# A change to a kernel

A Trainium2 kernel in raw Bass. Each change is traced through the code before it is run; then its result is given, and at the end why.

## The inputs

From the reference program:

~~~python
D_MODEL = 1024
BATCH = 1
SEQ = 256
DEPTH = 2
GRID_W = 64
CTX_LEN = 256
EPS = 1e-6
MLA_HEADS = 8
Q_LORA = 256
KV_LORA = 128
QK_NOPE = 64
QK_ROPE = 32
V_HEAD = 64
QK_HEAD = QK_NOPE + QK_ROPE
ROPE_BASE = 10000.0
Q_BLOCK = 128
FNET_GROUPS = 4
FNET_GROUP_DIM = 64
FNET_C = FNET_GROUPS * FNET_GROUP_DIM
CONV_C = 256
CONV_W = 31
N_BRANCH = 3
PEER_HEADS = 8
N_KEYS = 128
N_EXPERTS = N_KEYS * N_KEYS
D_KEY = 128
PEER_TOPK = 16
PEER_CHUNK = 128
KV_IN = KV_LORA + QK_ROPE
REST_SPLITS = [Q_LORA, Q_LORA + FNET_C, Q_LORA + FNET_C + 2 * CONV_C]
IN_COLS = KV_IN + Q_LORA + FNET_C + 2 * CONV_C + N_BRANCH * D_MODEL
HEAD_DIM = 64
N_HEADS = D_MODEL // HEAD_DIM
SWA_Q_HEADS = N_HEADS // 2
SWA_KV_HEADS = max(1, SWA_Q_HEADS // 4)
MOBA_HEADS = N_HEADS - SWA_Q_HEADS
SWA_WIDTH = SWA_Q_HEADS * HEAD_DIM
SWA_KV_WIDTH = SWA_KV_HEADS * HEAD_DIM
MOBA_WIDTH = MOBA_HEADS * HEAD_DIM
MIX_WIDTH = SWA_WIDTH + MOBA_WIDTH
SWA_WINDOW = 128
SWA_BLOCK = 128
MOBA_BLOCK = 256
def setup_inputs(seed=0):
    out = dict(first_inputs(seed))
    for name, value in second_inputs(seed + 1).items():
        if name != "x":
            out[name + "_2"] = value
    return out
def setup_inputs(seed=0):
    import zlib
    import numpy as np
    out = dict(_drawn_inputs(seed))
    spreads = {}
    factors = {'ctx': 3.669,
     'g_norm1': 6.839,
     'g_ckv': 8.0,
     'g_cq': 8.0,
     'g_qn': 8.0,
     'g_kn': 8.0,
     'b_dw': 6.181,
     'g_cln': 8.0,
     'b_cln': 8.0,
     'g_norm2': 4.405,
     'ada_b_2': 8.919,
     'mix_b_in_2': 20.298,
     'attn_sinks_2': 18.407,
     'group_gain_2': 22.096,
     'norm_pre_2': 6.517,
     'norm_post_2': 7.055}
    for name, (base, spread) in spreads.items():
        noise = np.random.default_rng([zlib.crc32(name.encode()), seed]).standard_normal(out[name].shape)
        drawn = base * np.exp(spread * noise) if base else spread * noise
        out[name] = __import__('jax').numpy.asarray(drawn.astype(out[name].dtype))
    for name, factor in factors.items():
        out[name] = (out[name] * factor).astype(out[name].dtype)
    return out
~~~

## The kernel

This version passes the check below. Parts that the changes do not touch are left out, as marked.

~~~python
import math
from collections import deque
from contextlib import contextmanager
import concourse.bass as bass
import numpy as np
from concourse import mybir
F32 = mybir.dt.float32
U32 = mybir.dt.uint32
ALU = mybir.AluOpType
ACT = mybir.ActivationFunctionType
AX = mybir.AxisListType.X
P = 128
D = 1024
KD = D // P
S = 256
# ... lines 16 to 34 left out
DFF = 2816
FCH = 256
# ... lines 37 to 40 left out
EARLY = 24
LATE_W = 384
# ... lines 43 to 47 left out
        self.sem, self.n = sem, 0
# ... lines 49 to 64 left out
class Program:
# ... lines 66 to 110 left out
        self.psc = nc.psum_tensor("ps", [P, 8, 512], F32)
        self.ps = self.psc.__enter__()
# ... lines 113 to 121 left out
        self.both = sb("both", [P, 2])
# ... lines 123 to 130 left out
        nc, a, ps, mod, xT, ident = self.nc, self.a, self.ps, self.mod, self.xT, self.ident
        cond, raw, wide, both = self.cond, self.condraw, self.wide, self.both
# ... lines 133 to 204 left out
        nc, ps, xT, mod, mT = self.nc, self.ps, self.xT, self.mod, self.qT
# ... lines 206 to 288 left out
        nc, ps, a, xT, hT = self.nc, self.ps, self.a, self.xT, self.hT
# ... lines 290 to 857 left out
        nc, ps, hT, branch = self.nc, self.ps, self.hT, self.branch
# ... lines 859 to 953 left out
        nc, ps, hT, branch, xT, mod = self.nc, self.ps, self.hT, self.branch, self.xT, self.mod
# ... lines 955 to 1182 left out
        nc, ps, a, hT = self.nc, self.ps, self.a, self.hT
# ... lines 1184 to 1336 left out
        nc, ps, a, ident, wring = self.nc, self.ps, self.a, self.ident, self.wring
# ... lines 1338 to 1689 left out
    def experts(self, l, weights):
        tiles = 2
        nc, ps, a, ident = self.nc, self.ps, self.a, self.ident
# ... lines 1693 to 1703 left out
        PARTS = [(0, slice(0, 1)), (0, slice(1, 2)), (0, slice(2, 4)), (0, slice(4, 8)), (1, slice(0, 8))]
# ... lines 1705 to 2061 left out
    def second_block(self):
        nc, ps, a, ones, ident, cond = self.nc, self.ps, self.a, self.ones, self.ident, self.cond
# ... lines 2064 to 2067 left out
        NCH, PARTS = DFF // FCH, (72 - EARLY) * P // LATE_W
# ... lines 2069 to 2094 left out
        def nth(F, j):
            return sum(ffn_slot(f, i) == ffn_slot(F, j) for f in range(F + 1) for i in range(NCH) if f < F or i <= j)
# ... lines 2097 to 2112 left out
        def split(F, j):
            return F * (NCH - 1) + j - 1
# ... lines 2115 to 2128 left out
        names = ("colsd", "biasd", "gated", "rowsd", "wgu0", "wgu1", "wd0", "wd1", "wm0", "wm1", "wmk", "wod", "m0", "m1", "weighted",
                 "gu", "silu", "hid", "down", "yfull", "ysq", "sum1", "root1", "xd", "xsq", "sum2", "root2", "inv2", "ha", "hb", "hfull",
# ... lines 2131 to 2133 left out
        with self.phase(*names) as (
                block, colsd, biasd, gated, rowsd, wgu0, wgu1, wd0, wd1, wm0, wm1, wmk, wod, m0, m1, weighted,
                gu, silu, hid, down, yfull, ysq, sum1, root1, xd, xsq, sum2, root2, inv2, ha, hb, hfull,
# ... lines 2137 to 2141 left out
            def _(sp):
# ... lines 2143 to 2149 left out
                def load_ffn(F):
                    l, f = divmod(F, 2)
                    wg, wu, wd = (a[n][l, f] for n in ("ffn_w_gate", "ffn_w_up", "ffn_w_down"))
                    def gate_and_up(j):
                        s = ffn_slot(F, j)
                        if j >= 2:
                            sp.wait_ge(gu.sem, 2 * NCH * F + 2 * (j - 1))
                        elif F == 2:
                            sp.wait_ge(gu.sem, 2 * NCH * F - 2 * (1 - j))
# ... lines 2159 to 2164 left out
                    def down_rows(j):
                        s = ffn_slot(F, j)
                        if j >= 2:
                            sp.wait_ge(down.sem, (NCH - 1) * F + j - 1)
                        elif F == 2:
                            sp.wait_ge(*((down.sem, (NCH - 1) * F) if j == 0 else (yfull.sem, 12)))
# ... lines 2171 to 2175 left out
                        if j == 3 and F == 2:
                            load_gates(3)
                    for j in range(2):
                        gate_and_up(j)
                        down_rows(j)
                    for j in range(2, NCH):
                        gate_and_up(j)
                        if j > 2:
                            down_rows(j - 1)
                    down_rows(NCH - 1)
                def load_mixer(l):
                    w_all = a["mix_w_in"][l].rearrange("(k p) n -> p k n", p=P)
                    def load(u, sig):
                        sp.dma_start(proj_slot(l, u), w_all[:, :, at[u]:at[u] + W[u]]).then_inc(sig.sem, 16)
                    for u in range(2):
                        sp.wait_ge(gu.sem, 2 * NCH * (2 * l + 1) - 2 * (1 - u))
                        load(u, wm[mix_slot(l, u)])
                    sp.wait_ge(down.sem, (NCH - 1) * (2 * l + 1))
                    load(3, wmk)
                    sp.wait_ge(full.sem, 17 * l + last_of[0])
                    load(2, wm[mix_slot(l, 2)])
                    sp.wait_ge(full.sem, 17 * l + last_of[1])
                    sp.wait_ge(yfull.sem, 4 * (3 * l + 1))
                    load(4, wm[mix_slot(l, 4)])
                    load_gates(3 * l + 1)
                    sp.wait_ge(full.sem, 17 * (l + 1))
                    for h in range(2):
                        sp.dma_start(wo[:, 4 * h:4 * h + 4], a["mix_w_out"][l, 512 * h:512 * (h + 1), :].rearrange("(k p) n -> p k n", p=P)).then_inc(
                            wod.sem, 16)
                    load_gates(3 * l + 2)
                for l in range(2):
                    sp.dma_start(cols_of[l][:], a["cols_second"][l]).then_inc(colsd.sem, 16)
                load_gates(0)
                load_rows(0)
                for l in range(2):
                    load_ffn(2 * l)
                    load_mixer(l)
                    load_ffn(2 * l + 1)
                for i in range(4):
                    t, c = divmod(i, 2)
                    sp.wait_ge(xd.sem, 4 * 6 + i + 1)
                    sp.dma_start(out[t * P:(t + 1) * P, c * 512:(c + 1) * 512], x2[:, t, c * 512:(c + 1) * 512]).then_inc(stored.sem, 16)
                sp.wait_ge(stored.sem, 64)
            @block.gpsimd
            def _(pool):
                for l in range(2):
                    pool.wait_ge(weighted.sem, KD * PARTS * (l + 1))
                    pool.memset(kbd, 0.0).then_inc(zeroed.sem, 1)
            @block.tensor
            def _(pe):
                mm = nc.tensor.matmul
                def turn_h(E):
                    for t in range(2):
                        for g in range(2):
                            pe.wait_ge((ha, hb)[g].sem, 2 * E + t + 1)
                            for k in range(4):
                                m = nc.tensor.transpose(ps[:, 2 * g + t, k * P:(k + 1) * P],
                                                        yc[:, t, (4 * g + k) * P:(4 * g + k + 1) * P], ident[:])
                            m.then_inc(hfull.sem, 1)
                def wait_h(E, k):
                    pe.wait_ge((outa, outb)[k // 4].sem, 4 * E + k % 4 + 1)
                def gate_up(F):
                    s = ffn_slot(F, 0)
                    pe.wait_ge(wgu[s].sem, 32 * nth(F, 0))
                    for i, k in enumerate(KORDER):
                        wait_h(3 * (F // 2) + 2 * (F % 2), k)
                        for n in range(2):
                            for q in range(2):
                                m = mm(ps[:, 6 + n, q * S:(q + 1) * S], up_slot(s, q)[:, k, n * P:(n + 1) * P], hT[:, k, 0:S],
                                       start=i == 0 and q == 0, stop=i == KD - 1, skip_group_check=True)
                            if i == KD - 1:
                                m.then_inc(gu.sem, 1)
                def split_gate_up(F, j):
                    s, n = ffn_slot(F, j), split(F, j)
                    low, high = up_slot(s, 0), up_slot(s, 1)
                    def product(bank, left, right, first):
                        for k in range(4):
                            m = mm(ps[:, bank, 0:S], left(k), right(k), start=first and k == 0, stop=k == 3, skip_group_check=True)
                        return m
                    if j == 1:
# ... lines 2256 to 2263 stand in the diff
                        pe.wait_ge(hid.sem, 2 * NCH * F + 2)
                    product(6, lambda k: combined_k(0, k), lambda k: sums[:, 0, k, :], True).then_inc(prods.sem, 1)
                    pe.wait_ge(tsum.sem, 4 * n + 3)
                    pe.wait_ge(hid.sem, 2 * NCH * F + 2 * j)
                    product(7, lambda k: combined_k(2, k), lambda k: high[:, k, :], True).then_inc(prods.sem, 1)
                    pe.wait_ge(kept.sem, n + 1)
                    product(4, lambda k: hT[:, 4 + k, 0:P], lambda k: low[:, 4 + k, :], False).then_inc(prods.sem, 1)
                    pe.wait_ge(took.sem, 2 * n + 1)
                    product(6, lambda k: combined_k(3, k), lambda k: high[:, 4 + k, :], False).then_inc(prods.sem, 1)
                    pe.wait_ge(took.sem, 2 * n + 2)
                    pe.wait_ge(tsum.sem, 4 * n + 4)
                    product(7, lambda k: hT[:, 4 + k, P:2 * P], lambda k: sums[:, 2, k, :], False).then_inc(gu.sem, 2)
                def turn_hidden(F, j):
                    pe.wait_ge(hidtok.sem, 2 * split(F, j) + 2)
                    for t, x in enumerate((first_of, low_of)):
                        for n in range(2):
                            m = nc.tensor.transpose(ps[:, 7, n * S + t * P:n * S + (t + 1) * P], x[:, n * P:(n + 1) * P], ident[:])
                    m.then_inc(turnedh.sem, 1)
                def down_(F, j):
                    s = ffn_slot(F, j)
                    pe.wait_ge(wdn[s].sem, 16 * nth(F, j))
                    pe.wait_ge(hid.sem, 2 * NCH * F + 2 * j + 2)
                    for t in range(2):
                        for c in range(2):
                            for k in range(2):
                                m = mm(bank(t, c), hff[:, j % 2, k, t * P:(t + 1) * P], down_slot(s)[:, k, c * 512:(c + 1) * 512],
                                       start=j == 0 and k == 0, stop=j == NCH - 1 and k == 1)
                            if j == NCH - 1:
                                m.then_inc(yfull.sem, 1)
                    if j < NCH - 1:
                        m.then_inc(down.sem, 1)
                def gate_row(b, X, c):
                    n = (GATE_AT[X % 3] * P) + c * 512
                    mm(ps[:, b, :], ones[:], lsum[:, n:n + 512], start=True, stop=True).then_inc(rowfull.sem, 1)
                def columns():
                    for i, n in enumerate((*range(8, 16), *range(24, 40))):
                        m = mm(ps[:, 6, 2 * i:2 * i + 2], lsum[:, n * P:(n + 1) * P], ones[:, 0:2], start=True, stop=True)
                    m.then_inc(colfull.sem, 1)
                def feed_forward(F):
                    l, f = divmod(F, 2)
                    gate_up(F)
# ... lines 2305 to 2311 stand in the diff
                            gate_row(4 + c, 3 * l, c)
                    down_(F, NCH - 1)
                def projection(l):
                    E = 3 * l + 1
                    pe.wait_ge(wm[mix_slot(l, 0)].sem, 16 * nth_mix(l, 0))
                    for i, k in enumerate(KORDER):
                        wait_h(E, k)
                        for n in range(4):
                            m = mm(ps[:, 4 + n, 0:S], proj_slot(l, 0)[:, k, n * P:(n + 1) * P], hT[:, k, 0:S], start=i == 0, stop=i == KD - 1)
                            if i == KD - 1:
                                m.then_inc(full.sem, 1)
                    for j, (u, n) in enumerate(tiles):
                        if u == 0:
                            continue
                        if u == 3:
                            pe.wait_ge(wmk.sem, 16 * (l + 1))
                        elif n == 0:
                            pe.wait_ge(wm[mix_slot(l, u)].sem, 16 * nth_mix(l, u))
                        if j >= 8:
                            pe.wait_ge(outd.sem, 17 * l + j - 7)
                        for k in range(KD):
                            m = mm(ps[:, (j + 4) % 8, 0:S], proj_slot(l, u)[:, k, n * P:(n + 1) * P], hT[:, k, 0:S], start=k == 0, stop=k == KD - 1)
                        m.then_inc(full.sem, 1)
                def project_v(l, g):
                    t, c = divmod(g, 2)
                    if g == 0:
                        pe.wait_ge(wm[mix_slot(l, 4)].sem, 16 * nth_mix(l, 4))
                    pe.wait_ge(outd.sem, 17 * l + (7, 8, NFM + 1, NFM + 2)[g])
                    for k in range(KD):
                        m = mm(ps[:, 2 + c, 0:VW // 2], hT[:, k, t * P:(t + 1) * P],
                               proj_slot(l, 4)[:, k, c * (VW // 2):(c + 1) * (VW // 2)], start=k == 0, stop=k == KD - 1)
                    m.then_inc(full.sem, 1)
                def attention(l):
                    def scores(i):
                        t, j = divmod(i, NP)
                        nk = P * (t + 1)
                        if i >= 2:
                            pe.wait_ge(scd.sem, 16 * l + i - 1)
                        k = kbd[:, 0 if j < 4 else j - 3, :].rearrange("p (c n) -> p c n", c=2)[:, :, 0:nk]
                        mm(ps[:, 4 + i % 2, 0:2 * nk], qt[:, j, t * P:(t + 1) * P], k, start=True, stop=True).then_inc(sfull.sem, 1)
                    def turn(i):
                        blocks = 2 * (i // NP + 1)
                        pe.wait_ge(eready.sem, 32 * l + 2 * i + 2)
                        if i >= 2:
                            pe.wait_ge(tcopied.sem, 16 * l + i - 1)
                        for b in range(blocks):
                            m = nc.tensor.transpose(ps[:, 6 + i % 2, b * P:(b + 1) * P], pr[:, i % 2, b * P:(b + 1) * P], ident[:])
                        m.then_inc(tfull.sem, 1)
                    def values(i):
                        t, j = divmod(i, NP)
                        pe.wait_ge(tcopied.sem, 16 * l + i + 1)
                        for c, h in enumerate(heads_of(j)):
                            vo = (h // 4) * HD if h < HA else HKV * HD + (h - HA) * HD
                            for b in range(t + 1):
                                m = mm(ps[:, 2 * t + h // HA, (h % HA) * HD:(h % HA + 1) * HD], pt[:, i % 2, (c * (t + 1) + b) * P:(c * (t + 1) + b + 1) * P],
                                       vt[:, b, vo:vo + HD], start=b == 0, stop=b == t)
                        m.then_inc(ofull.sem, 1)
                    def turn_y(t):
                        pe.wait_ge(ynd.sem, 2 * (2 * l + t + 1))
                        for g in range(2):
                            for k in range(4):
                                m = nc.tensor.transpose(ps[:, 2 * t + g, k * P:(k + 1) * P], ytok[:, (4 * g + k) * P:(4 * g + k + 1) * P], ident[:])
                            m.then_inc(ytfull.sem, 1)
                    def project(t, first, last):
                        for i in range(first, last):
                            c, k = divmod(i, KD)
                            if i == 0:
                                pe.wait_ge(wod.sem, 32 * (l + 1))
                                pe.wait_ge(ytd.sem, 2 * (2 * l + t + 1))
                            m = mm(bank(t, c), hT[:, k, S + t * P:S + (t + 1) * P], wo[:, k, c * 512:(c + 1) * 512], start=k == 0, stop=k == KD - 1)
                            if k == KD - 1:
                                m.then_inc(yfull.sem, 1)
                    project_v(l, 0)
                    pe.wait_ge(outd.sem, 17 * l + NFM)
                    for i in range(2 * NP + 3):
                        if i < 2 * NP:
                            scores(i)
                        if 2 <= i <= 2 * NP + 1:
                            turn(i - 2)
                        if i < 3:
# ... lines 2392 to 2429 left out
            def _(act):
# ... lines 2431 to 2483 left out
                def feed_forward(F):
                    l, f = divmod(F, 2)
                    for n in range(2):
                        act.wait_ge(gu.sem, 2 * NCH * F + n + 1)
                        run(sgf[:, 0, n, :], ps[:, 6 + n, 0:S], ACT.Silu).then_inc(silu.sem, 1)
                    for j in range(1, NCH):
# ... lines 2490 to 2495 left out
                        run(sgf[:, j % 2, 0, :], ps[:, 4, 0:S], ACT.Silu).then_inc(silu.sem, 1)
                        act.wait_ge(leftd.sem, n + 1)
                        run(sgf[:, j % 2, 1, :], left_of, ACT.Silu).then_inc(silu.sem, 1)
# ... lines 2499 to 2551 left out
            def _(dve):
# ... lines 2553 to 2643 left out
                def feed_forward(F):
# ... lines 2645 to 2658 left out
                    for n in range(2):
                        dve.wait_ge(silu.sem, 2 * NCH * F + n + 1)
                        v.tensor_tensor(hff[:, 0, n, :], sgf[:, 0, n, :], ps[:, 6 + n, S:2 * S], ALU.mult).then_inc(hid.sem, 1)
                    for j in range(1, NCH):
# ... lines 2663 to 2670 left out
                        if j + 1 < NCH:
# ... lines 2672 to 2674 left out
                        dve.wait_ge(silu.sem, 2 * NCH * F + 2 * j + 1)
                        done(dve, v.tensor_tensor(first_of, sgf[:, j % 2, 0, :], first_of, ALU.mult), hidtok)
                        dve.wait_ge(gu.sem, 2 * NCH * F + 2 * j + 2)
                        done(dve, v.tensor_tensor(left_of, ps[:, 7, 0:S], base_of, ALU.add), leftd)
                        if j + 1 < NCH:
                            last_sum(F, j + 1)
                        dve.wait_ge(silu.sem, 2 * NCH * F + 2 * j + 2)
# ... lines 2682 to 2907 left out
~~~

## The check

Each version is built for the chip and then run in the instruction-level simulator with its race detector on. The run must end, and the outputs must be finite and agree with the reference within bounds. A version can fail by a data race, a semaphore race, a deadlock, NaN or inf, wrong values, a read of memory that it has not written, or a refusal by the build. The simulator fills memory that was never written with NaN and refuses most reads of bytes that still belong to an earlier tile.

## Change 1, to the kernel above

~~~diff
--- before.py
+++ after.py
@@ -2256,8 +2256,12 @@
                         if F % 2:
                             pe.wait_ge(coefd.sem, 3 * (F // 2) + 3)
                         pe.wait_ge(combd.sem, 4 * (F + 1))
+                    else:
+                        pe.wait_ge(silu.sem, 2 * NCH * F + 2 * j - 1)
                     pe.wait_ge(wgu[s].sem, 32 * nth(F, j))
                     product(4, lambda k: hT[:, k, 0:P], lambda k: low[:, k, :], True).then_inc(prods.sem, 1)
+                    if j > 1:
+                        turn_hidden(F, j - 1)
                     pe.wait_ge(tsum.sem, 4 * n + 2)
                     product(5, lambda k: combined_k(1, k), lambda k: sums[:, 1, k, :], True).then_inc(prods.sem, 1)
                     if j == 1:
@@ -2305,7 +2309,7 @@
                     for j in range(1, NCH):
                         split_gate_up(F, j)
                         down_(F, j - 1)
-                        turn_hidden(F, j)
+                    turn_hidden(F, NCH - 1)
                     if f == 0:
                         pe.wait_ge(weighted.sem, KD * PARTS * (l + 1))
                         for c in range(2):
~~~

### Trace

1. Hunk 1, in `split_gate_up`: an `else` (j > 1) waits `silu.sem >= 2*NCH*F + 2*j - 1` ahead of the first bank 4 product. For j > 1, `turn_hidden(F, j - 1)` now follows that product; it waits on `hidtok`, reads `first_of` and `low_of`, writes bank 7 and increments `turnedh`. Hunk 2, in `feed_forward`: the per-j `turn_hidden(F, j)` goes, and one `turn_hidden(F, NCH - 1)` follows the loop.

2. Count of turns. NCH = 2816/256 = 11. Before, turns ran for j = 1..10. Now chunks 2..10 issue turns 1..9 and the tail issues turn 10. With F = 0, `split(0, j) = j - 1`, so the `hidtok` thresholds stay 2, 4, ..., 20. `turnedh` still rises ten times per F, in the same order.

3. What moved on the tensor queue? Old: down(j-2), turn(j-1), product4(j), product5(j). New: down(j-2), product4(j), turn(j-1), product5(j). Only the first bank 4 product crosses the turn. Products on banks 5, 6 and 7 still follow the `hidtok` wait.

4. Does product4(j) overwrite bank 4 too early? It loses the cover of `hidtok`. The reader of the finished bank is `run(sgf[:, j % 2, 0, :], ps[:, 4, 0:S], ACT.Silu).then_inc(silu.sem, 1)`. Chunk 0 gives two increments per F, so for chunk j-1 this is increment 2(j-1)+1 = 2j-1. At F=0: j=2 waits 3, j=6 waits 11, j=10 waits 19. At F=1, j=2 it is 22+3 = 25. The wait matches the reader exactly. The earlier bank 4 reader, the one behind `kept`, finished before the second accumulation, because `pe.wait_ge(kept.sem, n + 1)` stands there. Chunk 1 follows chunk 0, which used banks 6 and 7, and its path is unchanged.

5. Could the early `prods` increment let `base_of` be overwritten while chunk j-1 still reads it? The read is `v.tensor_tensor(left_of, ps[:, 7, 0:S], base_of, ALU.add)` with `leftd`. The keeper's line is left out; reading PSUM, it must be on ScalarE or VectorE. On ScalarE, chunk j-1 passes `act.wait_ge(leftd.sem, n + 1)` before the loop reaches chunk j. On VectorE, the add goes through `done` in chunk j-1, before anything of chunk j in the loop. Either placement orders the read first, as far as the printed loops show.

6. Do `first_of` and `low_of` survive until turn(j-1)? New values of `low_of` need later products of chunk j, which the tensor queue issues after the turn, and the Trainium skill states that matmuls start and complete in program order. Only product4(j) is available early, and its copy has to leave `first_of` and `low_of` alone until the turn has read them. The exact destination line is left out.

7. Bank 7. Turn(j-1) writes all 512 columns after `hidtok >= 2*split+2`; the second token follows the silu of `left_of`, which follows `leftd`, the bank 7 read. Product 7 of chunk j waits `hid.sem >= 2*NCH*F + 2*j`, the evacuation of turn(j-1). For j=2 that is 4, for j=10 it is 20. The turn now sits earlier in the same function, ahead of this wait, so it is not blocked by it. `down_(F, j-1)` waits for the same 2j.

8. Does a cycle form? Turn(j-1) now stands behind `wgu[s]` for chunk j and behind silu 2j-1. That silu needs chunk j-1's bank 4, already issued. The load of chunk j waits `gu.sem >= 2*NCH*F + 2*(j-1)`, complete after chunk j-2. At F = 2, `load_gates(3)` lies between the loads of chunks 4 and 5, and its consumer is left out. Would a consumer at the end of VectorE's chunk 4 block it? VectorE runs `last_sum(F, j + 1)` before the second hidden multiply, and those sums use the weights of chunk j+1. So `hidtok` for chunk 4 already depended on chunk 5's weights, and the new wait adds no dependency.

9. Tail. After j=10: split, down 9, turn 10, then down 10 waiting `hid >= 22`. This is the old sequence. `gate_row` on banks 4 and 5 still follows turn 10, so its cover by `hidtok` remains.

10. Semaphores. `silu` is raised only by ScalarE in order, and `prods` only by the tensor queue in unchanged order; no clear is added. Transposes and operands keep their shapes.

11. Weighing: the riskiest access is product4(j) over bank 4, closed by `pe.wait_ge(silu.sem, 2 * NCH * F + 2 * j - 1)`. The residual risk is in the unprinted keeper and gate weighting lines. The forecast is a pass.

Verdict before the run: it passes the check (chance of passing: 85 in 100).

### Result

The version passed the check. It also gave the right result on a Trainium2 chip.

## Why change 1 passed

A near version failed with a data race:

~~~text
PsumBankConflict: PSUM bank conflict (core 0): PE WRITE(ps) and the earlier Activation READ(ps) both use PSUM bank 4, partitions 0-31, and nothing orders them: the earlier instruction is Activation instruction #1301 and engine PE is only synchronized with Activation instructions through #1300.
Prior Instruction I-23257 : ACT Activation wait:S[p13_prods]>=5 out=[dt.float32@sgf_92_set+512:[[1024, 128], [1, 256]]] in=[dt.float32@ps_set+2048:[[4096, 128], [1, 256]], 0, 1, 0] func=ActivationFunctionType.Silu  update:S[p13_silu]++1
[cut]
~~~

From that version to this one:

~~~diff
--- before.py
+++ after.py
@@ -2257,4 +2257,6 @@
                             pe.wait_ge(coefd.sem, 3 * (F // 2) + 3)
                         pe.wait_ge(combd.sem, 4 * (F + 1))
+                    else:
+                        pe.wait_ge(silu.sem, 2 * NCH * F + 2 * j - 1)
                     pe.wait_ge(wgu[s].sem, 32 * nth(F, j))
                     product(4, lambda k: hT[:, k, 0:P], lambda k: low[:, k, :], True).then_inc(prods.sem, 1)
~~~

Moving `turn_hidden(F, j - 1)` behind the first bank 4 product takes away that product's cover. `pe.wait_ge(hidtok.sem, 2 * split(F, j) + 2)` used to stand ahead of it, and those tokens follow ScalarE's Silu read of bank 4. The new `pe.wait_ge(silu.sem, 2 * NCH * F + 2 * j - 1)` restores the order.

Chunk 0 raises `silu` twice and each later chunk twice. The bank 4 Silu of chunk j-1 is therefore increment 2(j-1)+1 = 2j-1, which is 3 for F=0, j=2.

The near version lacks only the `else` and this wait. Its message names a PE write of bank 4 against the Activation Silu into `sgf_92_set+512`, with PE synchronized one instruction short. Offset 512 is `sgf[:, 1, 0, :]`, an odd chunk. `p13_prods>=5` fits the first five `prods` increments of chunk 1 (banks 4, 5, 6, 7, 4). The unordered write is likely the first product of chunk 2; the message does not give its id.

The rule is in the message and in the Trainium skill's PSUM page: two engines must not be in one bank and quadrant at once, so the write has to be ordered after the read.

The trace in hindsight. The forecast was right. Step 4 decided it: it named the displaced `hidtok` cover, found the bank 4 Silu as the reader and matched it to increment 2j-1. Its values recount: 3, 11, 19, and 25 for F=1, j=2. Steps 5 and 6 rested on left-out lines for the keeper's engine and the destination of its copy. Step 8 rested on left-out lines for `last_sum` and the consumer of the gate weights. The pass shows no race there and no deadlock in the simulated run, and the chip run gave the right result. It does not show which engine does the keeping.

To carry over. When a matmul is moved ahead of a wait that covered its PSUM bank only indirectly, find the last reader of that bank and count its semaphore increment. Then check that a wait that covers that increment, directly or indirectly, stands before the write.
